# A change to a kernel

A Trainium2 kernel in Tile for eight cores. Each change is traced through the code before it is run; then its result is given, and at the end why.

## The inputs

From the reference program:

~~~python
D_MODEL = 1024
BATCH = 1
SEQ = 1024
DEPTH = 1
CHUNK = 64
HEAD_DIM = 64
PLE_DIM = 256
EPS = 1e-6
A_HEADS = 8
A_KV_HEADS = 2
A_GROUP = A_HEADS // A_KV_HEADS
A_WINDOW = 128
A_BAND_CHUNKS = A_WINDOW // CHUNK
A_WIDTH = A_HEADS * HEAD_DIM
A_QKV = (A_HEADS + 2 * A_KV_HEADS) * HEAD_DIM
B_HEADS = 16
B_HEAD_DIM = 64
B_WIDTH = B_HEADS * B_HEAD_DIM
B_GROUPS = 2
B_STATE = 128
B_CONV = 4
B_XBC = B_WIDTH + 2 * B_GROUPS * B_STATE
B_IN = B_WIDTH + B_XBC + B_HEADS
C_HEADS = 8
C_WIDTH = C_HEADS * HEAD_DIM
C_LEFT_CHUNKS = 8
C_BAND_CHUNKS = C_LEFT_CHUNKS + 1
C_REL_FUTURE = CHUNK - 1
C_REL_PAST = 256
C_REL_SIZE = C_REL_FUTURE + C_REL_PAST + 1
C_QKV = 3 * C_WIDTH
MIX_WIDTH = A_WIDTH + B_WIDTH + C_WIDTH
IN_WIDTH = A_QKV + B_IN + C_QKV
PEER_HEADS = 8
PEER_KEYS = 128
PEER_EXPERTS = PEER_KEYS * PEER_KEYS
PEER_KEY_DIM = 256
PEER_TOPK = 16
PEER_TOKEN_BLOCK = 128
kernel_name = "hybrid_stream_swa_ssd_chunkrel_peer"
~~~

The reference program's inputs, by name, type and shape, before any split over the cores:

~~~text
x: bfloat16 [1, 1024, 1024]
p: bfloat16 [1, 1, 1024, 256]
mix_norm: bfloat16 [1, 1024]
w_in: bfloat16 [1, 1024, 4880]
a_q_norm: bfloat16 [1, 64]
a_k_norm: bfloat16 [1, 64]
a_sinks: bfloat16 [1, 8]
a_out_norm: bfloat16 [1, 512]
b_conv_w: bfloat16 [1, 4, 1536]
b_conv_b: bfloat16 [1, 1536]
b_dt_bias: bfloat16 [1, 16]
b_a_log: bfloat16 [1, 16]
b_d: bfloat16 [1, 16]
b_out_norm: bfloat16 [1, 1024]
c_q_norm: bfloat16 [1, 64]
c_k_norm: bfloat16 [1, 64]
c_rel_bias: bfloat16 [1, 8, 320]
c_out_norm: bfloat16 [1, 512]
w_out: bfloat16 [1, 2048, 1024]
ffn_norm: bfloat16 [1, 1024]
peer_w_query: bfloat16 [1, 1024, 2048]
peer_sub_keys: bfloat16 [1, 8, 2, 128, 128]
peer_u: bfloat16 [1, 16384, 1024]
peer_v: bfloat16 [1, 16384, 1024]
ple_norm: bfloat16 [1, 1024]
ple_w_gate: bfloat16 [1, 1024, 1024]
ple_w_proj: bfloat16 [1, 256, 1024]
~~~

## The kernel

This version passes the check below. Parts that the changes do not touch are left out, as marked.

~~~python
import numpy as np
import concourse.bass as bass
from concourse import mybir
BF = mybir.dt.bfloat16
F32 = mybir.dt.float32
I32 = mybir.dt.int32
ACT = mybir.ActivationFunctionType
OP = mybir.AluOpType
AX = mybir.AxisListType
RG = [list(range(8))]
EPS = 1e-6
NEG = -30000.0
DUMP = None
def input_shard_spec():
    e = ("core_a", "core_b", "hbm")
    return {
        "p": (None, None, e, None),
        "a_sinks": (None, e),
        "b_dt_bias": (None, e),
        "b_a_log": (None, e),
        "b_d": (None, e),
        "c_rel_bias": (None, e, None),
        "peer_u": (None, e, None),
        "peer_v": (None, e, None),
    }
def _const_tables():
    m = np.arange(128)[:, None]
    c = np.arange(128)[None, :]
    f = lambda a: np.asarray(a, np.float32) * np.ones((128, 1), np.float32)
    ident = f(m == c)
    anti = f(m + c == 127)
    gt = f(m > c)
    le = f(m <= c)
    causal = f(np.where(c >= m, 0.0, NEG))
    ones = f(np.ones((128, 128)))
    blk = f((m // 64) == (c // 64))
    sel0 = f(c < 64)
    sel1 = f(c >= 64)
    iota = f(c)
    d0 = -np.abs(c - m).astype(np.float32)
    d1 = -np.abs(c - m + 128).astype(np.float32)
    msk0 = np.where((m >= 64) & (c < 64), NEG, 0.0)
    msk1 = np.where((m >= 64) & (c < 64), 0.0, NEG)
    c2 = np.arange(256)[None, :]
    wsel = f(c2 == 112 + m % 16)
    tabs = [ident, anti, gt, le, causal, ones, blk, sel0, sel1, iota, f(d0), f(d1), f(msk0), f(msk1), wsel[:, 0:128], wsel[:, 128:256]]
    return np.concatenate(tabs, axis=1).astype(np.float32)
def kernel(tc, ins, outs):
    nc = tc.nc
    V, S, G, T = nc.vector, nc.scalar, nc.gpsimd, nc.tensor
    out = outs[0]
    pid = nc.sync.partition_id()
    hi = pid // 4
    def dump(name, ap):
        if DUMP is not None and name in DUMP:
            d = nc.dram_tensor("dump_" + name, list(ap.shape), ap.dtype)
            nc.sync.dma_start(out=d[tuple(slice(None) for _ in ap.shape)], in_=ap)
    def bc(ap, axis, n):
        a = ap.unsqueeze(axis)
        sh = list(a.shape)
        sh[axis] = n
        return a.broadcast_to(sh)
    import contextlib
    es = contextlib.ExitStack()
    big = es.enter_context(tc.sbuf_pool(name="big", bufs=1))
    small = es.enter_context(tc.sbuf_pool(name="small", bufs=1))
    ps = es.enter_context(tc.psum_pool(name="ps", bufs=1))
    KB = 1024
    regions = {}
    def at(off, shape, dtype, name, bufs=1):
        return big.tile(shape, dtype, name=name, offset=int(off), bufs=bufs)
    class Bump:
        def __init__(self, lo, hi_):
            self.p, self.hi = lo, hi_
        def take(self, shape, dtype, bufs=1):
            n = int(np.prod(shape[1:])) * (2 if dtype == BF else 4)
            n = (n + 31) // 32 * 32
            o = self.p
            self.p += n * bufs
            assert self.p <= self.hi, (self.p, self.hi)
            return o
        def __call__(self, shape, dtype, name, bufs=1):
            return big.tile(shape, dtype, name=name, offset=self.take(shape, dtype, bufs), bufs=bufs)
        def ring(self, shape, dtype, name, bufs):
            o = self.take(shape, dtype, bufs)
            return lambda: big.tile(shape, dtype, name=name, offset=o, bufs=bufs)
    def p1(name):
        return ps.tile([128, 512], F32, name=name, tag="p1", bufs=4)
    def p2(name):
        return ps.tile([128, 1024], F32, name=name, tag="p2", bufs=2)
    NLE = "natural_log_exp_and_others"
    ET = mybir.EngineType
    mixs = contextlib.ExitStack()
    mixs.enter_context(tc.manual_schedule(engines={ET.Activation, ET.Pool, ET.SP}))
    ctab = small.tile([128, 16, 128], BF, name="ctab")
    cd = nc.inline_tensor(_const_tables(), name="ctab_dram")
    gmix = small.tile([128, 8], BF, name="gmix")
    G.dma_start(out=gmix[:], in_=ins["mix_norm"][0].rearrange("(k p) -> p k", p=128))
    G.dma_start(out=ctab[:].rearrange("p a b -> p (a b)"), in_=cd[:, :])
    ident, anti, gtm, lem, caus, ones, blk, sel0, sel1, iota = (ctab[:, i, :] for i in range(10))
    sels = [sel0, sel1]
    dist, amsk = ctab[:, 10:12, :], ctab[:, 12:14, :]
    eps_t = small.tile([128, 1], F32, name="eps_t")
    V.memset(eps_t[:], EPS)
    one_f = small.tile([1, 1], F32, name="one_f")
    V.memset(one_f[:], 1.0)
    onesm = small.tile([128, 128], BF, name="onesm")
    V.memset(onesm[:], 1.0)
    UT = at(0, [128, 8, 2048], BF, "UT")
    wO = at(64 * KB, [128, 8, 2, 1024], BF, "wO")
    mr = Bump(32 * KB, 64 * KB)
    mr2 = Bump(96 * KB, 128 * KB)
    mr3 = Bump(160 * KB, 184 * KB)
    def fixed(off, shape, dtype, name, bufs):
        return lambda: at(off, shape, dtype, name, bufs)
    f_sq = fixed(172 * KB, [128, 1024], BF, "sq", 2)
    f_qkr = fixed(176 * KB, [128, 1024], F32, "qkr", 2)
    f_P = mr.ring([128, 912], BF, "P", 2)
    f_PT = mr.ring([128, 7, 128], BF, "PT", 2)
    f_On = mr.ring([128, 128], BF, "On", 2)
    f_t1 = mr2.ring([128, 4, 128], F32, "t1", 2)
    xT = at(128 * KB, [128, 8, 1024], BF, "xT")
    wB = at(144 * KB, [128, 8, 768], BF, "wB")
# ... lines 124 to 126 left out
    def ldx(k):
        nc.sync.dma_start_transpose(out=xT[:, k, :], in_=x2[:, 128 * k:128 * k + 128])
    def wslice(dst, off, n):
        nc.sync.dma_start(out=dst, in_=wi[:, :, bass.ds(off, n)])
# ... lines 131 to 144 left out
    def colvec(name, src, n):
        t = small.tile([128, n], BF, name=name)
        G.dma_start(out=t[:], in_=src.rearrange("(k p) -> p k", p=128))
        return t
    cw = small.tile([128, 3, 4], BF, name="cw")
    cb = small.tile([128, 3], BF, name="cb")
# ... lines 151 to 156 left out
    gq = small.tile([128, 2], BF, name="gq")
# ... lines 158 to 160 left out
    hb = small.tile([128, 8], BF, name="hb")
# ... lines 162 to 167 left out
    slope = small.tile([128, 1], F32, name="slope")
# ... lines 169 to 173 left out
    fdr = nc.dram_tensor("fdr", [1, 576], BF)
    G.dma_start(out=fdr[:, :], in_=fext[:])
    HC = mr2([128, 5, 128], BF, "HC")
# ... lines 177 to 180 left out
    relc = small.tile([128, 1], BF, name="relc")
# ... lines 182 to 185 left out
    goac = small.tile([128, 8], BF, name="goac")
# ... lines 187 to 192 left out
    def cbuf(nm):
        t = mr([128, 1056], BF, nm)
        G.memset(t[:, 0:3], 0.0)
        return t
    xp, bp, cp = cbuf("xp"), cbuf("bp"), cbuf("cp")
    knA, knC = (mr([128, 1024], BF, "kn%d" % j) for j in range(2))
    wod = ins["w_out"][0]
    nc.sync.dma_start(out=wO[:, :, 0, :], in_=wod[512:1536, :].rearrange("(r p) d -> p r d", p=128))
    nc.sync.dma_start(out=wO[0:64, :, 1, :], in_=wod[0:512, :].rearrange("(r p) d -> p r d", p=64))
    nc.sync.dma_start(out=wO[64:128, :, 1, :], in_=wod[1536:2048, :].rearrange("(r p) d -> p r d", p=64))
    xown = small.tile([128, 1024], BF, name="xown")
    nc.sync.dma_start(out=xown[:], in_=x2[bass.ds(pid * 128, 128), :])
    U = ins["peer_u"][0]
    for k in range(8):
        nc.sync.dma_start_transpose(out=UT[:, k, :], in_=U[:, 128 * k:128 * k + 128])
    skT = small.tile([128, 16, 128], BF, name="skT")
# ... lines 209 to 215 left out
    G.memset(xd[:, :, 1, 0:64], 0.0)
    S.preload_act_table_set(NLE)
    dg = mr2([128, 12, 128], BF, "dg")
    ddg = small.tile([128, 128], BF, name="ddg")
    raw = {}
    ssx = p2("ssx")
    xpp = p2("xpp")
    bpp = [p1("bpp%d" % n) for n in range(2)]
    def proj(o, g, n, k):
        T.matmul(o, wB[:, k, 128 * g:128 * g + 128], xT[:, k, 512 * n:512 * n + 512], start=k == 0, stop=k == 7)
    for k in range(8):
        sq = f_sq()
        S.activation(sq[:], xT[:, k, :], ACT.Square)
        V.tensor_scalar(xT[:, k, :], xT[:, k, :], gmix[:, k:k + 1], None, OP.mult)
        for n in range(2):
            proj(xpp[:, 512 * n:512 * n + 512], 3, n, k)
        for n in range(2):
            proj(bpp[n][:], 4, n, k)
        for n in range(2):
            T.matmul(ssx[:, 512 * n:512 * n + 512], onesm[:], sq[:, 512 * n:512 * n + 512], start=k == 0, stop=k == 7)
    rB = mr([128, 1024], F32, "rB")
    for n in range(2):
        cl = slice(512 * n, 512 * n + 512)
        S.activation(rB[:, cl], ssx[:, cl], ACT.Ln, bias=eps_t[:], scale=1.0 / 1024)
        S.activation(rB[:, cl], rB[:, cl], ACT.Exp, scale=-0.5)
    gqf = small.tile([128, 2], F32, name="gqf")
    V.tensor_scalar(gqf[:, 0:1], gq[:, 0:1], 0.125, None, OP.mult)
    V.tensor_copy(gqf[:, 1:2], gq[:, 1:2])
    cbf = small.tile([128, 3], F32, name="cbf")
    V.tensor_copy(cbf[:], cb[:])
    hbf = small.tile([128, 8], F32, name="hbf")
    V.tensor_copy(hbf[:, 0:6], hb[:, 0:6])
    for i in range(3):
        for k in range(4):
            V.tensor_scalar(dg[:, 4 * i + k, :], ident, cw[:, i, k:k + 1], None, OP.mult)
    V.tensor_scalar(ddg[:], ident, hbf[:, 5:6], None, OP.mult)
    BA = small.tile([128, 2, 128], BF, name="BA")
    V.scalar_tensor_tensor(BA[:], dist, slope[:], amsk, OP.mult, OP.add)
    sinkc = small.tile([128, 1], BF, name="sinkc")
    V.tensor_copy(sinkc[:], hb[:, 4:5])
    identf = small.tile([128, 128], F32, name="identf")
    V.tensor_copy(identf[:], ident)
    qk_off = mr.p
    QQ, KK, zz = (mr([128, 1024], BF, nm) for nm in ("QQ", "KK", "zz"))
    def pgroup(dst, off, g):
        for n in range(2):
            pp = p1("proj")
            for k in range(8):
                proj(pp[:], g, n, k)
            V.tensor_tensor(dst[:, off + 512 * n:off + 512 * n + 512], pp[:], rB[:, 512 * n:512 * n + 512], OP.mult)
    for n in range(2):
        V.tensor_tensor(xp[:, 3 + 512 * n:515 + 512 * n], xpp[:, 512 * n:512 * n + 512], rB[:, 512 * n:512 * n + 512], OP.mult)
    for n in range(2):
        V.tensor_tensor(bp[:, 3 + 512 * n:515 + 512 * n], bpp[n][:], rB[:, 512 * n:512 * n + 512], OP.mult)
    pgroup(QQ, 0, 0)
    pgroup(KK, 0, 1)
    rTp = p1("rTp")
    for j in range(8):
        T.matmul(rTp[:, j:j + 1], rB[0:1, 128 * j:128 * j + 128], one_f[:], start=True, stop=True)
    rT = small.tile([128, 8], F32, name="rT")
    V.tensor_copy(rT[:], rTp[:, 0:8])
    def qknorm(i, src):
        sq = f_sq()
        sp = p2("qks")
        rr = f_qkr()
        for n in range(2):
            cl = slice(512 * n, 512 * n + 512)
            V.tensor_tensor(sq[:, cl], src[:, cl], src[:, cl], OP.mult)
            T.matmul(sp[:, cl], blk, sq[:, cl], start=True, stop=True)
            S.activation(rr[:, cl], sp[:, cl], ACT.Ln, bias=eps_t[:], scale=1.0 / 64)
            S.activation(rr[:, cl], rr[:, cl], ACT.Exp, scale=-0.5)
        for n in range(2):
            cl = slice(512 * n, 512 * n + 512)
            if i == 0:
                V.scalar_tensor_tensor(qn[:, cl], src[:, cl], gqf[:, i:i + 1], rr[:, cl], OP.mult, OP.mult)
            else:
                for j, t in enumerate((knA, knC)):
                    hp = slice(64 * j, 64 * j + 64)
                    V.scalar_tensor_tensor(t[hp, cl], src[hp, cl], gqf[hp, 1:2], rr[hp, cl], OP.mult, OP.mult)
    qn = mr([128, 1024], BF, "qn")
    VV = mr([128, 8, 128], BF, "VV")
    dtr = small.tile([128, 8, 2], F32, name="dtr")
    def vproj(j0):
        nj = min(3, 8 - j0)
        vp = p1("vp")
        vpv = vp[:, 0:390].rearrange("p (a b) -> p a b", a=3)
        for j in range(nj):
            for k in range(8):
                T.matmul(vpv[:, j, :], xT[:, k, 128 * (j0 + j):128 * (j0 + j) + 128], wV[:, k, :],
                         start=k == 0, stop=k == 7)
        rbc = rT[:, j0:j0 + nj]
        V.tensor_tensor(VV[:, j0:j0 + nj, :], vpv[:, 0:nj, 0:128], bc(rbc, 2, 128), OP.mult)
        V.tensor_tensor(dtr[:, j0:j0 + nj, :], vpv[:, 0:nj, 128:130], bc(rbc, 2, 2), OP.mult)
# ... lines 309 to 312 left out
    vproj(6)
    V.tensor_tensor(dtr[:], dtr[:], bc(hbf[:, 0:2], 1, 8), OP.add)
    ta = small.tile([128, 8, 2], F32, name="ta")
    V.tensor_scalar(ta[:], dtr[:], -1.0, None, OP.mult)
    V.tensor_tensor(ta[:], dtr[:], ta[:], OP.min)
    S.activation(ta[:], ta[:], ACT.Exp)
    S.activation(ta[:], ta[:], ACT.Ln, bias=1.0)
    dt = small.tile([128, 8, 2], F32, name="dt")
    V.scalar_tensor_tensor(dt[:], dtr[:], 0.0, ta[:], OP.max, OP.add)
    av = small.tile([128, 2], F32, name="av")
    S.activation(av[:], hbf[:, 2:4], ACT.Exp)
    da = small.tile([128, 2, 8], F32, name="da")
    V.scalar_tensor_tensor(da[:].rearrange("p h c -> p c h"), dt[:], -1.0, bc(av[:], 1, 8), OP.mult, OP.mult)
    dah = small.tile([128, 2, 8], BF, name="dah")
    dal = small.tile([128, 2, 8], BF, name="dal")
# ... lines 328 to 330 left out
    R = mr3([128, 2, 2, 8, 128], BF, "Rhl")
# ... lines 332 to 334 left out
    YA = mr2([128, 8, 128], BF, "YA")
    YB = mr2([128, 8, 128], BF, "YB")
    nmA = small.tile([128, 8], F32, name="nmA")
    nmC = small.tile([128, 8], F32, name="nmC")
    z2 = small.tile([128, 8, 2], F32, name="z2")
    rz = small.tile([128, 8, 2], F32, name="rz")
    Obk = {}
    def attn1(t):
        q0 = 128 * t
        qs = slice(q0, q0 + 128)
        lo = 0 if t > 0 else 128
        nk = min(t, 4) + 1
        k0 = 128 * (t - nk + 1)
        w = 128 * nk
        n0 = min(512, w)
        s = p2("s")
        T.matmul(s[:, 0:n0], qn[:, qs], knC[:, k0:k0 + n0], start=True, stop=False)
        if w > 512:
            T.matmul(s[:, 512:w], qn[:, qs], knC[:, k0 + 512:k0 + w], start=True, stop=False)
        for j in range(nk):
            T.matmul(s[:, 128 * j:128 * j + 128], HC[:, nk - 1 - j, :], anti, start=False, stop=j == min(3, nk - 1))
        T.matmul(s[:, 640 + lo:896], qn[:, qs], knA[:, q0 - 128 + lo:q0 + 128], start=w <= 512, stop=False)
        T.matmul(s[:, 896:897], ident, sinkc[:], start=False, stop=False)
        if t > 0:
            T.matmul(s[:, 640:768], BA[:, 1, :], ident, start=False, stop=False)
        T.matmul(s[:, 768:896], BA[:, 0, :], ident, start=False, stop=True)
        V.tensor_reduce(nmC[:, t:t + 1], s[:, 0:w], AX.X, OP.max, negate=True)
        V.tensor_reduce(nmA[:, t:t + 1], s[:, 640 + lo:897], AX.X, OP.max, negate=True)
        P = f_P()
        S.activation(P[:, 0:w], s[:, 0:w], ACT.Exp, bias=nmC[:, t:t + 1], accum_out=z2[:, t, 1:2])
        S.activation(P[:, 640 + lo:897], s[:, 640 + lo:897], ACT.Exp, bias=nmA[:, t:t + 1], accum_out=z2[:, t, 0:1])
        return P
    def attn2(t, P):
        lo = 0 if t > 0 else 128
        nk = min(t, 4) + 1
        V.reciprocal(rz[:, t, :], z2[:, t, :])
        pt = ps.tile([128, 7, 128], BF, name="pt", tag="p1", bufs=4)
        PT = f_PT()
        for j in range(nk):
            T.transpose(pt[:, j, :], P[:, 128 * j:128 * j + 128], ident)
        for j in range(5 + lo // 128, 7):
            T.transpose(pt[:, j, :], P[:, 128 * j:128 * j + 128], ident)
# ... lines 377 to 381 left out
    def attn3(t, PT):
# ... lines 383 to 386 left out
        O = Obk[0][:, 128 * (t % 2):128 * (t % 2) + 128]
        OT = Obk[0][:, 256:512].bitcast(BF)
# ... lines 389 to 396 left out
    def attn4(t, On, OT):
        T.transpose(OT[:, 128 * (t % 2):128 * (t % 2) + 128], On[:], ident)
        if t % 2 == 1:
            S.activation(YA[:, t - 1:t + 1, :], OT[:, 0:256].rearrange("p (a b) -> p a b", a=2), ACT.Copy)
    def conv(i, src, t):
        for n in range(2):
            cpz = p1("conv")
            for k in range(4):
                T.matmul(cpz[:], dg[:, 4 * i + k, :], src[:, 512 * n + k:512 * n + k + 512],
                         start=k == 0, stop=k == 3)
            S.activation(t[:, 512 * n:512 * n + 512], cpz[:], ACT.Silu, bias=cbf[:, i:i + 1])
    X, Bm, Cm = (mr2([128, 1024], BF, "sil%d" % i) for i in range(3))
    sz = mr2([128, 1024], BF, "sz")
    dte = small.tile([128, 2, 2, 8], F32, name="dte")
# ... lines 411 to 416 left out
    def bsteps():
        tot = p1("tot")
        T.matmul(tot[:, 0:16], gtm, dah[:].rearrange("p h c -> p (h c)"), start=True, stop=False)
        T.matmul(tot[:, 0:16], gtm, dal[:].rearrange("p h c -> p (h c)"), start=False, stop=True)
        T.matmul(tot[:, 16:32], ones, dah[:].rearrange("p h c -> p (h c)"), start=True, stop=False)
        T.matmul(tot[:, 16:32], ones, dal[:].rearrange("p h c -> p (h c)"), start=False, stop=True)
        S.activation(dte[:].rearrange("p a h c -> p (a h c)"), tot[:, 0:32], ACT.Exp)
        xtp = ps.tile([128, 1024], BF, name="xtp", tag="p1", bufs=4)
        for c in range(8):
            T.transpose(xtp[:, 128 * c:128 * c + 128], X[:, 128 * c:128 * c + 128], ident)
        btp = ps.tile([128, 1024], BF, name="btp", tag="p1", bufs=4)
        for c in range(8):
            T.transpose(btp[:, 128 * c:128 * c + 128], Bm[:, 128 * c:128 * c + 128], ident)
        xtv = xtp[:].rearrange("p (c h q) -> p c h q", c=8, h=2)
        for h in range(2):
# ... lines 432 to 438 left out
        for c0, nn in ((0, 4), (4, 3)):
            stp = p1("stp")
            for j in range(nn):
                c = c0 + j
                T.matmul(stp[:, 128 * j:128 * j + 128], bt[:, c, :], xe[:, c, :, :].rearrange("p h q -> p (h q)"), start=True, stop=True)
            for j in range(nn):
                c = c0 + j
                for h in range(2):
                    hs = slice(64 * h, 64 * h + 64)
                    V.scalar_tensor_tensor(St[:, c + 1, hs], St[:, c, hs], dte[:, 1, h, c:c + 1],
                                           stp[:, 128 * j + 64 * h:128 * j + 64 * h + 64], OP.mult, OP.add)
            yield
        S.activation(Sb[:, 1:8, :], St[:, 1:8, :], ACT.Copy)
        MT = mr3([128, 2, 8, 128], BF, "MT")
        for c0 in (0, 4):
            for h in range(2):
                sg = p1("sg")
                sgv = sg[:].rearrange("p (a b) -> p a b", b=128)
                T.matmul(sgv, gtm, R[:, 0, h, c0:c0 + 4, :], start=True, stop=False)
                T.matmul(sgv, gtm, R[:, 1, h, c0:c0 + 4, :], start=False, stop=False)
                T.matmul(sgv, ident, bc(caus, 1, 4), start=False, stop=True)
                S.activation(dec[:, h, c0:c0 + 4, :], sgv, ACT.Exp)
            cbp = p1("cbp")
            for c in range(4):
                cs = slice(128 * (c0 + c), 128 * (c0 + c) + 128)
                T.matmul(cbp[:, 128 * c:128 * c + 128], Bm[:, cs], Cm[:, cs], start=True, stop=True)
            for h in range(2):
                V.tensor_tensor(MT[:, h, c0:c0 + 4, :], cbp[:].rearrange("p (a b) -> p a b", b=128), dec[:, h, c0:c0 + 4, :], OP.mult)
            yield
            ep = p1("ep")
            epv = ep[:].rearrange("p (a b) -> p a b", b=128)
            for i, (h, l) in enumerate(((0, 0), (0, 1), (1, 0), (1, 1))):
                T.matmul(epv, sels[h], R[:, l, h, c0:c0 + 4, :], start=i == 0, stop=i == 3)
            S.activation(Ee[:, c0:c0 + 4, :], epv, ACT.Exp)
            yo = p1("yo")
            for c in range(4):
                cc_ = c0 + c
                cs = slice(128 * cc_, 128 * cc_ + 128)
                if cc_ > 0:
                    T.matmul(yo[:, 128 * c:128 * c + 128], Sb[:, cc_, :], Cm[:, cs], start=True, stop=True)
            t1 = f_t1()
            a0 = 1 if c0 == 0 else 0
            V.tensor_tensor(t1[:, a0:4, :], yo[:].rearrange("p (a b) -> p a b", b=128)[:, a0:4, :], Ee[:, c0 + a0:c0 + 4, :], OP.mult)
            yield
            yd = p1("yd")
            for c in range(4):
                cc_ = c0 + c
                cs = slice(128 * cc_, 128 * cc_ + 128)
                o = yd[:, 128 * c:128 * c + 128]
                T.matmul(o, ddg[:], X[:, cs], start=True, stop=False)
                T.matmul(o, xd[:, cc_, 0, :], MT[:, 0, cc_, :], start=False, stop=False)
                T.matmul(o, xd[:, cc_, 1, :], MT[:, 1, cc_, :], start=False, stop=True)
            ydv = yd[:].rearrange("p (a b) -> p a b", b=128)
            if a0:
                V.tensor_copy(t1[:, 0, :], ydv[:, 0, :])
            V.tensor_tensor(t1[:, a0:4, :], t1[:, a0:4, :], ydv[:, a0:4, :], OP.add)
            V.tensor_tensor(YB[:, c0:c0 + 4, :], t1[:], sz[:].rearrange("p (a b) -> p a b", b=128)[:, c0:c0 + 4, :], OP.mult)
            yield
    bs = bsteps()
    st = {}
    def step(t):
        if t + 1 < 8:
            st["P", t + 1] = attn1(t + 1)
        if t - 1 >= 0:
            attn4(t - 1, *st["O", t - 1])
        PT = attn2(t, st["P", t])
        st["PT"] = PT
    def step3(t):
        st["O", t] = attn3(t, st["PT"])
# ... lines 508 to 516 left out
    S.activation(sz[:], zz[:], ACT.Silu)
    S.preload_act_table_set(NLE)
    step3(1)
    wQ = at(128 * KB, [128, 8, 2048], BF, "wQ")
    nc.sync.dma_start(out=wQ[:], in_=ins["peer_w_query"][0].rearrange("(k p) n -> p k n", p=128))
    YRB = at(qk_off, [128, 8, 128], BF, "YRB")
    YRA = at(qk_off + 2 * KB, [128, 8, 128], BF, "YRA")
    ysq = at(36 * KB, [128, 2, 8, 128], BF, "ysq")
    yn = at(40 * KB, [128, 2, 8, 128], BF, "yn")
    rs = small.tile([128, 2, 128], F32, name="rs")
    h1 = small.tile([128, 1024], F32, name="h1")
    s1 = small.tile([128, 2], F32, name="s1")
    ss = small.tile([128, 1], F32, name="ss")
    hn = at(176 * KB, [128, 1024], BF, "hn")
    uT = at(178 * KB, [128, 8, 128], BF, "uT")
    def ynorm(g, YR):
        V.tensor_tensor(ysq[:, g], YR[:], YR[:], OP.mult)
        ns = p1("ns")
        for r in range(8):
            T.matmul(ns[:, 0:128], ones if g == 0 else blk, ysq[:, g, r, :], start=r == 0, stop=r == 7)
        S.activation(rs[:, g, :], ns[:, 0:128], ACT.Ln, bias=eps_t[:], scale=1.0 / (1024 if g == 0 else 512))
        S.activation(rs[:, g, :], rs[:, g, :], ACT.Exp, scale=-0.5)
        for r in range(8):
            V.scalar_tensor_tensor(yn[:, g, r, :], YR[:, r, :], (gob if g == 0 else goac)[:, r:r + 1], rs[:, g, :], OP.mult, OP.mult)
    with tc.collective(replica_groups=RG, shared_outs=[YRB[:], YRA[:]], sems=2) as cc:
        for t in range(2, 8):
            step(t)
            next(bs, None)
            step3(t)
            next(bs, None)
        incb = cc.remote_dma_broadcast_einops(YRB[:], YB[:], remote_sem=cc.sems[0], rearrange="R p S t -> S p R t")
        attn4(7, *st["O", 7])
        inca = cc.remote_dma_broadcast_einops(YRA[:], YA[:], remote_sem=cc.sems[1], rearrange="R p S t -> S p R t")
        cc.wait_inc(cc.sems[0], incb, acquire=[YRB[:]])
        ho = p2("ho")
        ynorm(0, YRB)
        for r in range(8):
            for n in range(2):
                T.matmul(ho[:, 512 * n:512 * n + 512], yn[:, 0, r, :], wO[:, r, 0, 512 * n:512 * n + 512], start=r == 0, stop=False)
        cc.wait_inc(cc.sems[1], inca, acquire=[YRA[:]])
    mixs.close()
    es.enter_context(tc.manual_schedule(engines={ET.PE, ET.DVE, ET.Activation, ET.Pool, ET.SP}))
    ynorm(1, YRA)
    for n in range(2):
        cl = slice(512 * n, 512 * n + 512)
        for r in range(8):
            T.matmul(ho[:, cl], yn[:, 1, r, :], wO[:, r, 1, cl], start=False, stop=r == 7)
        V.tensor_tensor(h1[:, cl], ho[:, cl], xown[:, cl], OP.add)
        S.activation(hn[:, cl], h1[:, cl], ACT.Square, accum_out=s1[:, n:n + 1])
    V.tensor_tensor(ss[:], s1[:, 0:1], s1[:, 1:2], OP.add)
    S.activation(ss[:], ss[:], ACT.Ln, bias=eps_t[:], scale=1.0 / 1024)
    S.activation(ss[:], ss[:], ACT.Exp, scale=-0.5)
    dump("h1", h1[:])
    XA = at(160 * KB, [128, 8, 8, 128], BF, "XA")
    with tc.collective(replica_groups=RG, shared_outs=[XA[:]], sems=2) as cc:
        incs = []
        for n in range(2):
            cl = slice(512 * n, 512 * n + 512)
            ks = slice(4 * n, 4 * n + 4)
            V.tensor_scalar(hn[:, cl], h1[:, cl], ss[:], None, OP.mult)
        for n in range(2):
            ks = slice(4 * n, 4 * n + 4)
            tp = ps.tile([128, 512], BF, name="tp", tag="p1", bufs=4)
            for k in range(4):
                T.transpose(tp[:, 128 * k:128 * k + 128], hn[:, 512 * n + 128 * k:512 * n + 128 * k + 128], ident)
            V.tensor_tensor(uT[:, ks, :], tp[:].rearrange("p (a b) -> p a b", b=128), bc(gffn[:, ks], 2, 128), OP.mult)
            incs.append(cc.remote_dma_broadcast_einops(XA[:, :, ks, :], uT[:, ks, :], remote_sem=cc.sems[n], repeat="R p k t -> S p R k t"))
        for n in range(2):
            cc.wait_inc(cc.sems[n], incs[n], acquire=[XA[:, :, 4 * n:4 * n + 4, :]])
    ii = small.tile([128, 128], I32, name="ii")
    G.iota(ii[:], [[1, 128]], base=0, channel_multiplier=0)
    qT = at(44 * KB, [128, 16, 128], BF, "qT")
    enc = at(48 * KB, [128, 16, 128], F32, "enc")
# ... lines 590 to 592 left out
    def query(gg):
        qp = p1("qp")
        for g in range(4):
            for k in range(8):
                T.matmul(qp[:, 128 * g:128 * g + 128], wQ[:, k, 128 * (4 * gg + g):128 * (4 * gg + g) + 128], uT[:, k, :],
                         start=k == 0, stop=k == 7)
        S.activation(qT[:, 4 * gg:4 * gg + 4, :], qp[:].rearrange("p (a b) -> p a b", b=128), ACT.Copy)
    def scores(gg):
        g0 = 4 * gg
        sp = p1("sc")
        for g in range(4):
            T.matmul(sp[:, 128 * g:128 * g + 128], qT[:, g0 + g, :], skT[:, g0 + g, :], start=True, stop=True)
# ... lines 605 to 623 left out
    def u_block(b):
        it, half = b // 2, b % 2
        pu = ps.tile([128, 512], F32, name="pu", tag="p1", bufs=4)
        puv = pu[:].rearrange("p (r t) -> p r t", r=4)
        for k in range(8):
            T.matmul(puv, UT[:, k, 128 * it:128 * it + 128], XAv[:, k, 4 * half:4 * half + 4, :], start=k == 0, stop=k == 7)
        S.activation(act[:, it, :, 4 * half:4 * half + 4, :], pu[:].rearrange("p (r q t) -> p q r t", r=4, q=8), ACT.Gelu)
# ... lines 631 to 638 left out
    code = rt([128, 8, 50], I32, "code")
# ... lines 640 to 645 left out
    for (a, na, nb) in ((0, 1, 16), (1, 1, 8), (2, 1, 5), (3, 1, 4), (4, 1, 3), (5, 3, 2), (8, 8, 1)):
        cand.append((o, na * nb, a, na, nb))
        o += na * nb
    def combos(dst, s1, s2, op):
        for (o, n, a, na, nb) in cand:
            V.tensor_tensor(dst[:, :, o:o + n].rearrange("p h (a b) -> p h a b", a=na),
                            bc(s1[:, :, a:a + na], 3, nb), bc(s2[:, :, 0:nb], 2, na), op)
    combos(cs_, tv[:, 0], tv[:, 1], OP.add)
    for h in range(8):
        V.max(b8[:, h, 0:8], cs_[:, h, :])
# ... lines 656 to 670 left out
    zs = small.tile([128, 8], F32, name="zs")
    V.tensor_reduce(zs[:], ee[:], AX.X, OP.add)
    V.reciprocal(zs[:], zs[:])
    V.tensor_scalar(zs[:], zs[:], 1.0 + 2.0 ** -9, None, OP.mult)
# ... lines 675 to 691 left out
    dump("ijg", ijg[:])
    ijp = p1("ijgT")
    for a in range(3):
        T.transpose(ijp[:, 128 * a:128 * a + 128], ijg[:, a, :], identf[:])
    ijT = small.tile([128, 3, 128], BF, name="ijT")
# ... lines 697 to 701 left out
    pt_ = small.tile([128, 256], BF, name="pt_")
    nc.sync.dma_start(out=pt_[:], in_=ins["p"][0, 0])
    iom = at(156 * KB, [128, 128, 16], BF, "iom")
    G.tensor_copy(iom[:], bc(iota, 2, 16))
    GR = at(96 * KB, [128, 8, 8, 16, 16], BF, "GR")
    ub = NU1
    def gmul(q, i0, i1):
        av_ = act[:, i0:i1, q, :, :]
        V.tensor_tensor(av_, av_, GR[:, q].rearrange("p r i t -> p i r t")[:, i0:i1], OP.mult)
    IA = 12
    with tc.collective(replica_groups=RG, shared_outs=[GR[:]], sems=8) as cc:
        incs = []
        for g in range(8):
            Aoh = at(128 * KB, [128, 128, 16], BF, "Aoh", 2)
            Boh = at(136 * KB, [128, 128, 16], BF, "Boh", 2)
            tsl = slice(16 * g, 16 * g + 16)
            V.tensor_tensor(Aoh[:], iom[:], bc(ijT[:, 0, tsl], 1, 128), OP.is_equal)
            V.tensor_tensor(Boh[:], iom[:], bc(ijT[:, 1, tsl], 1, 128), OP.is_equal)
            V.tensor_tensor(Boh[:], Boh[:], bc(ijT[:, 2, tsl], 1, 128), OP.mult)
            for _ in range(2 if g % 2 == 0 else 1):
                u_block(ub)
                ub += 1
            Gs = at(144 * KB, [128, 128, 16], BF, "Gs", 2)
            for t0 in (0, 8):
                pg = p2("pg")
                for j in range(8):
                    T.matmul(pg[:, 128 * j:128 * j + 128], Boh[:, :, t0 + j], Aoh[:, :, t0 + j], start=True, stop=True)
                S.activation(Gs[:, :, t0:t0 + 8], pg[:].rearrange("p (t i) -> p i t", t=8), ACT.Copy)
            incs.append(cc.remote_dma_broadcast_einops(
                GR[:, g], Gs[:].rearrange("p (s i) t -> p s i t", s=8), remote_sem=cc.sems[g],
                rearrange="R p S i t -> S p R i t"))
            if g > 0:
                cc.wait_inc(cc.sems[g - 1], incs[g - 1], acquire=[GR[:, g - 1]])
        cc.wait_inc(cc.sems[7], incs[7], acquire=[GR[:, 7]])
    for q in range(8):
        if ub < 32:
# ... lines 738 to 740 left out
    assert ub == 32
    wGt = at(160 * KB, [128, 8, 1024], BF, "wGt")
    nc.sync.dma_start(out=wGt[:], in_=ins["ple_w_gate"][0].rearrange("(k p) n -> p k n", p=128))
    pT = small.tile([128, 2, 128], BF, name="pT")
    pj = at(176 * KB, [128, 1024], BF, "pj")
    OB = at(0, [128, 8, 1024], BF, "OB")
    RR = at(178 * KB, [128, 1024], BF, "RR")
    h2 = at(128 * KB, [128, 1024], F32, "h2")
    h2b = at(132 * KB, [128, 1024], BF, "h2b")
    scr = at(134 * KB, [128, 1024], BF, "scr")
    gT = at(136 * KB, [128, 8, 128], BF, "gT")
    FO = at(138 * KB, [128, 2, 512], BF, "FO")
    FR = at(16 * KB, [128, 2, 8, 512], BF, "FR")
    s2 = small.tile([128, 2], F32, name="s2")
    s3 = small.tile([128, 1], F32, name="s3")
    RL = at(180 * KB, [128, 2, 1024], BF, "RL")
    wsel = ctab[:, 14:16, :].rearrange("p a b -> p (a b)")
    def tailA(p0, p1_, src):
        pp_ = slice(p0, p1_)
        for n in range(2):
            cl = slice(512 * n, 512 * n + 512)
            V.tensor_tensor(h2[pp_, cl], src[pp_, cl], h1[pp_, cl], OP.add)
            S.activation(h2b[pp_, cl], h2[pp_, cl], ACT.Copy)
        for n in range(2):
            cl = slice(512 * n, 512 * n + 512)
            S.activation(scr[pp_, cl], h2[pp_, cl], ACT.Square, accum_out=s2[pp_, n:n + 1])
        V.tensor_tensor(s3[pp_], s2[pp_, 0:1], s2[pp_, 1:2], OP.add)
        S.activation(s3[pp_], s3[pp_], ACT.Ln, bias=eps_t[pp_], scale=1.0 / 1024)
        S.activation(s3[pp_], s3[pp_], ACT.Exp, scale=-0.5)
    def tailT(p0, p1_):
        for n in range(2):
            tq = ps.tile([128, 512], BF, name="tq", tag="p1", bufs=4)
            for k in range(4):
                kk = 4 * n + k
                T.transpose(tq[:, 128 * k + p0:128 * k + p1_], h2b[p0:p1_, 128 * kk:128 * kk + 128], ident[p0:p1_, p0:p1_])
            V.tensor_copy(gT[:, 4 * n:4 * n + 4, p0:p1_], tq[:].rearrange("p (a b) -> p a b", b=128)[:, :, p0:p1_])
    def tailG(p0, p1_, cc, sems):
        pp_ = slice(p0, p1_)
        incs = []
        for n in range(2):
            cl = slice(512 * n, 512 * n + 512)
            gp = p1("gp")
            for k in range(8):
                T.matmul(gp[0:p1_, :], gT[:, k, 0:p1_], wGt[:, k, cl], start=k == 0, stop=k == 7)
            sg = at(140 * KB, [128, 512], F32, "sgm", 2)
            S.activation(sg[pp_], gp[pp_, :], ACT.Sigmoid, scale=s3[pp_])
            V.tensor_tensor(sg[pp_], sg[pp_], pj[pp_, cl], OP.mult)
            V.tensor_tensor(FO[pp_, n, :], sg[pp_], h2[pp_, cl], OP.add)
            incs.append(cc.remote_dma_broadcast_einops(FR[pp_, n], FO[pp_, n, :], remote_sem=sems[n], repeat="R p d -> S p R d"))
        return incs
    def fin(p0, p1_, n):
        nc.sync.dma_start(out=out[0, :, 512 * n:512 * n + 512].rearrange("(r p) d -> p r d", p=128)[p0:p1_], in_=FR[p0:p1_, n])
    NE = 96
    def vpiece(q):
        gmul(q, IA, 16)
        for n in range(2):
            po = p1("po")
            for i in range(16):
                T.matmul(po[:], act[:, i, q].rearrange("p r t -> p (r t)"), Vs[:, i, 512 * n:512 * n + 512],
                         start=i == 0, stop=i == 15)
            if n % 2:
                S.activation(OB[:, q, 512 * n:512 * n + 512], po[:], ACT.Copy)
            else:
                V.tensor_copy(OB[:, q, 512 * n:512 * n + 512], po[:])
            if q == 7 and n == 0:
                tailT(0, NE)
    for q in range(6):
        vpiece(q)
        with tc.collective(replica_groups=RG, shared_outs=[RR[16 * q:16 * q + 16, :]], shared_ins=[OB[:, q]], sems=1) as cc:
            inc = cc.remote_dma_broadcast_einops(RR[16 * q:16 * q + 16, :], OB[:, q], remote_sem=cc.sems[0],
                                                 reduce="R (S t) d -> S t d", sizes={"t": 16}, op=OP.add)
            cc.wait_inc(cc.sems[0], inc, acquire=[RR[16 * q:16 * q + 16, :]], acquire_for_writing=[OB[:, q]])
        if q == 2:
            ptp = ps.tile([128, 1024], BF, name="ptp", tag="p1", bufs=4)
            for k in range(2):
                T.transpose(ptp[:, 128 * k:128 * k + 128], pt_[:, 128 * k:128 * k + 128], ident)
            V.tensor_copy(pT[:], ptp[:, 0:256].rearrange("p (a b) -> p a b", b=128))
            for n in range(2):
                pp = p1("pjp")
                for k in range(2):
                    T.matmul(pp[:], pT[:, k, :], wP[:, k, 512 * n:512 * n + 512], start=k == 0, stop=k == 1)
                S.activation(pj[:, 512 * n:512 * n + 512], pp[:], ACT.Copy)
        if q == 3:
            for k in range(8):
                V.tensor_scalar(wGt[:, k, :], wGt[:, k, :], gple[:, k:k + 1], None, OP.mult)
    with tc.collective(replica_groups=RG, shared_outs=[RL[:], FR[:]], sems=6) as cc:
        incs = []
        hsum = p2("hsum")
        def send(q):
            incs.append(cc.remote_dma_broadcast_einops(RL[:, q - 6], OB[:, q], remote_sem=cc.sems[q - 6],
                                                       rearrange="R (S t) d -> S (R t) d", sizes={"t": 16}))
        def sums(q):
            for n in range(2):
                T.matmul(hsum[:, 512 * n:512 * n + 512], wsel[:, 112 - 16 * q:240 - 16 * q], RL[:, q - 6, 512 * n:512 * n + 512],
                         start=q == 6, stop=q == 7)
        vpiece(6)
        send(6)
        S.preload_act_table_set(NLE)
        tailA(0, NE, RR)
        vpiece(7)
        send(7)
        S.preload_act_table_set("sigmoid_and_others")
        for q in (6, 7):
            cc.wait_inc(cc.sems[q - 6], incs[q - 6], acquire=[RL[:, q - 6]])
        sums(6)
        ie = tailG(0, NE, cc, cc.sems[2:4])
        sums(7)
        S.preload_act_table_set(NLE)
        tailA(NE, 128, hsum)
        S.preload_act_table_set("sigmoid_and_others")
        tailT(NE, 128)
        il = tailG(NE, 128, cc, cc.sems[4:6])
        for n in range(2):
            cc.wait_inc(cc.sems[2 + n], ie[n], acquire=[FR[0:NE, n]])
        for n in range(2):
            cc.wait_inc(cc.sems[4 + n], il[n], acquire=[FR[NE:128, n]])
        for n in range(2):
            fin(0, NE, n)
        for n in range(2):
            fin(NE, 128, n)
    es.close()
~~~

## The check

Each version is built for the chip and then run in the instruction-level simulator with its race detector on. The run must end, and the outputs must be finite and agree with the reference within bounds. A version can fail by a data race, a semaphore race, a deadlock, NaN or inf, wrong values, a read of memory that it has not written, or a refusal by the build. The simulator fills memory that was never written with NaN and refuses most reads of bytes that still belong to an earlier tile. Tile gives a tile its slot at its first write; tiles of one tag take their slots in the order in which the code first writes them, while other ready work may be reordered; a deadlock over slots is found when the kernel is built.

## Change 1, to the kernel above

~~~diff
--- before.py
+++ after.py
@@ -43,7 +43,7 @@
     msk1 = np.where((m >= 64) & (c < 64), 0.0, NEG)
     c2 = np.arange(256)[None, :]
     wsel = f(c2 == 112 + m % 16)
-    tabs = [ident, anti, gt, le, causal, ones, blk, sel0, sel1, iota, f(d0), f(d1), f(msk0), f(msk1), wsel[:, 0:128], wsel[:, 128:256]]
+    tabs = [ident, anti, gt, le, causal, ones, blk, sel0, sel1, iota, f(d0), f(d1), f(msk0), f(msk1), wsel[:, 0:128], wsel[:, 128:256], blk / 512.0]
     return np.concatenate(tabs, axis=1).astype(np.float32)
 def kernel(tc, ins, outs):
     nc = tc.nc
@@ -92,7 +92,7 @@
     ET = mybir.EngineType
     mixs = contextlib.ExitStack()
     mixs.enter_context(tc.manual_schedule(engines={ET.Activation, ET.Pool, ET.SP}))
-    ctab = small.tile([128, 16, 128], BF, name="ctab")
+    ctab = small.tile([128, 17, 128], BF, name="ctab")
     cd = nc.inline_tensor(_const_tables(), name="ctab_dram")
     gmix = small.tile([128, 8], BF, name="gmix")
     G.dma_start(out=gmix[:], in_=ins["mix_norm"][0].rearrange("(k p) -> p k", p=128))
@@ -105,7 +105,7 @@
     one_f = small.tile([1, 1], F32, name="one_f")
     V.memset(one_f[:], 1.0)
     onesm = small.tile([128, 128], BF, name="onesm")
-    V.memset(onesm[:], 1.0)
+    V.memset(onesm[:], 1.0 / 1024)
     UT = at(0, [128, 8, 2048], BF, "UT")
     wO = at(64 * KB, [128, 8, 2, 1024], BF, "wO")
     mr = Bump(32 * KB, 64 * KB)
@@ -236,7 +236,7 @@
     rB = mr([128, 1024], F32, "rB")
     for n in range(2):
         cl = slice(512 * n, 512 * n + 512)
-        S.activation(rB[:, cl], ssx[:, cl], ACT.Ln, bias=eps_t[:], scale=1.0 / 1024)
+        S.activation(rB[:, cl], ssx[:, cl], ACT.Ln, bias=eps_t[:])
         S.activation(rB[:, cl], rB[:, cl], ACT.Exp, scale=-0.5)
     gqf = small.tile([128, 2], F32, name="gqf")
     V.tensor_scalar(gqf[:, 0:1], gq[:, 0:1], 0.125, None, OP.mult)
@@ -533,8 +533,8 @@
         V.tensor_tensor(ysq[:, g], YR[:], YR[:], OP.mult)
         ns = p1("ns")
         for r in range(8):
-            T.matmul(ns[:, 0:128], ones if g == 0 else blk, ysq[:, g, r, :], start=r == 0, stop=r == 7)
-        S.activation(rs[:, g, :], ns[:, 0:128], ACT.Ln, bias=eps_t[:], scale=1.0 / (1024 if g == 0 else 512))
+            T.matmul(ns[:, 0:128], onesm[:] if g == 0 else ctab[:, 16, :], ysq[:, g, r, :], start=r == 0, stop=r == 7)
+        S.activation(rs[:, g, :], ns[:, 0:128], ACT.Ln, bias=eps_t[:])
         S.activation(rs[:, g, :], rs[:, g, :], ACT.Exp, scale=-0.5)
         for r in range(8):
             V.scalar_tensor_tensor(yn[:, g, r, :], YR[:, r, :], (gob if g == 0 else goac)[:, r:r + 1], rs[:, g, :], OP.mult, OP.mult)
@@ -548,11 +548,11 @@
         attn4(7, *st["O", 7])
         inca = cc.remote_dma_broadcast_einops(YRA[:], YA[:], remote_sem=cc.sems[1], rearrange="R p S t -> S p R t")
         cc.wait_inc(cc.sems[0], incb, acquire=[YRB[:]])
-        ho = p2("ho")
+        ho = [p1("ho%d" % n) for n in range(2)]
         ynorm(0, YRB)
         for r in range(8):
             for n in range(2):
-                T.matmul(ho[:, 512 * n:512 * n + 512], yn[:, 0, r, :], wO[:, r, 0, 512 * n:512 * n + 512], start=r == 0, stop=False)
+                T.matmul(ho[n][:], yn[:, 0, r, :], wO[:, r, 0, 512 * n:512 * n + 512], start=r == 0, stop=False)
         cc.wait_inc(cc.sems[1], inca, acquire=[YRA[:]])
     mixs.close()
     es.enter_context(tc.manual_schedule(engines={ET.PE, ET.DVE, ET.Activation, ET.Pool, ET.SP}))
@@ -560,11 +560,11 @@
     for n in range(2):
         cl = slice(512 * n, 512 * n + 512)
         for r in range(8):
-            T.matmul(ho[:, cl], yn[:, 1, r, :], wO[:, r, 1, cl], start=False, stop=r == 7)
-        V.tensor_tensor(h1[:, cl], ho[:, cl], xown[:, cl], OP.add)
-        S.activation(hn[:, cl], h1[:, cl], ACT.Square, accum_out=s1[:, n:n + 1])
+            T.matmul(ho[n][:], yn[:, 1, r, :], wO[:, r, 1, cl], start=False, stop=r == 7)
+        V.tensor_tensor(h1[:, cl], ho[n][:], xown[:, cl], OP.add)
+        S.activation(hn[:, cl], h1[:, cl], ACT.Square, scale=1.0 / 32, accum_out=s1[:, n:n + 1])
     V.tensor_tensor(ss[:], s1[:, 0:1], s1[:, 1:2], OP.add)
-    S.activation(ss[:], ss[:], ACT.Ln, bias=eps_t[:], scale=1.0 / 1024)
+    S.activation(ss[:], ss[:], ACT.Ln, bias=eps_t[:])
     S.activation(ss[:], ss[:], ACT.Exp, scale=-0.5)
     dump("h1", h1[:])
     XA = at(160 * KB, [128, 8, 8, 128], BF, "XA")
@@ -761,12 +761,15 @@
             cl = slice(512 * n, 512 * n + 512)
             V.tensor_tensor(h2[pp_, cl], src[pp_, cl], h1[pp_, cl], OP.add)
             S.activation(h2b[pp_, cl], h2[pp_, cl], ACT.Copy)
+    def tailS(p0, p1_):
+        pp_ = slice(p0, p1_)
         for n in range(2):
             cl = slice(512 * n, 512 * n + 512)
-            S.activation(scr[pp_, cl], h2[pp_, cl], ACT.Square, accum_out=s2[pp_, n:n + 1])
+            S.activation(scr[pp_, cl], h2[pp_, cl], ACT.Square, scale=1.0 / 32, accum_out=s2[pp_, n:n + 1])
         V.tensor_tensor(s3[pp_], s2[pp_, 0:1], s2[pp_, 1:2], OP.add)
-        S.activation(s3[pp_], s3[pp_], ACT.Ln, bias=eps_t[pp_], scale=1.0 / 1024)
+        S.activation(s3[pp_], s3[pp_], ACT.Ln, bias=eps_t[pp_])
         S.activation(s3[pp_], s3[pp_], ACT.Exp, scale=-0.5)
+        S.preload_act_table_set("sigmoid_and_others")
     def tailT(p0, p1_):
         for n in range(2):
             tq = ps.tile([128, 512], BF, name="tq", tag="p1", bufs=4)
@@ -774,20 +777,19 @@
                 kk = 4 * n + k
                 T.transpose(tq[:, 128 * k + p0:128 * k + p1_], h2b[p0:p1_, 128 * kk:128 * kk + 128], ident[p0:p1_, p0:p1_])
             V.tensor_copy(gT[:, 4 * n:4 * n + 4, p0:p1_], tq[:].rearrange("p (a b) -> p a b", b=128)[:, :, p0:p1_])
-    def tailG(p0, p1_, cc, sems):
+    def tailM(p0, p1_, n):
+        gp = p1("gp")
+        for k in range(8):
+            T.matmul(gp[0:p1_, :], gT[:, k, 0:p1_], wGt[:, k, 512 * n:512 * n + 512], start=k == 0, stop=k == 7)
+        return gp
+    def tailF(p0, p1_, n, gp, cc, sem):
         pp_ = slice(p0, p1_)
-        incs = []
-        for n in range(2):
-            cl = slice(512 * n, 512 * n + 512)
-            gp = p1("gp")
-            for k in range(8):
-                T.matmul(gp[0:p1_, :], gT[:, k, 0:p1_], wGt[:, k, cl], start=k == 0, stop=k == 7)
-            sg = at(140 * KB, [128, 512], F32, "sgm", 2)
-            S.activation(sg[pp_], gp[pp_, :], ACT.Sigmoid, scale=s3[pp_])
-            V.tensor_tensor(sg[pp_], sg[pp_], pj[pp_, cl], OP.mult)
-            V.tensor_tensor(FO[pp_, n, :], sg[pp_], h2[pp_, cl], OP.add)
-            incs.append(cc.remote_dma_broadcast_einops(FR[pp_, n], FO[pp_, n, :], remote_sem=sems[n], repeat="R p d -> S p R d"))
-        return incs
+        cl = slice(512 * n, 512 * n + 512)
+        sg = at(140 * KB, [128, 512], F32, "sgm", 2)
+        S.activation(sg[pp_], gp[pp_, :], ACT.Sigmoid, scale=s3[pp_])
+        V.tensor_tensor(sg[pp_], sg[pp_], pj[pp_, cl], OP.mult)
+        V.tensor_tensor(FO[pp_, n, :], sg[pp_], h2[pp_, cl], OP.add)
+        return cc.remote_dma_broadcast_einops(FR[pp_, n], FO[pp_, n, :], remote_sem=sem, repeat="R p d -> S p R d")
     def fin(p0, p1_, n):
         nc.sync.dma_start(out=out[0, :, 512 * n:512 * n + 512].rearrange("(r p) d -> p r d", p=128)[p0:p1_], in_=FR[p0:p1_, n])
     NE = 96
@@ -806,6 +808,8 @@
                 tailT(0, NE)
     for q in range(6):
         vpiece(q)
+        if q == 0:
+            S.preload_act_table_set(NLE)
         with tc.collective(replica_groups=RG, shared_outs=[RR[16 * q:16 * q + 16, :]], shared_ins=[OB[:, q]], sems=1) as cc:
             inc = cc.remote_dma_broadcast_einops(RR[16 * q:16 * q + 16, :], OB[:, q], remote_sem=cc.sems[0],
                                                  reduce="R (S t) d -> S t d", sizes={"t": 16}, op=OP.add)
@@ -835,21 +839,26 @@
                          start=q == 6, stop=q == 7)
         vpiece(6)
         send(6)
-        S.preload_act_table_set(NLE)
         tailA(0, NE, RR)
+        tailS(0, NE)
         vpiece(7)
         send(7)
-        S.preload_act_table_set("sigmoid_and_others")
-        for q in (6, 7):
-            cc.wait_inc(cc.sems[q - 6], incs[q - 6], acquire=[RL[:, q - 6]])
+        cc.wait_inc(cc.sems[0], incs[0], acquire=[RL[:, 0]])
         sums(6)
-        ie = tailG(0, NE, cc, cc.sems[2:4])
+        ge = [tailM(0, NE, 0)]
+        cc.wait_inc(cc.sems[1], incs[1], acquire=[RL[:, 1]])
+        ie = [tailF(0, NE, 0, ge[0], cc, cc.sems[2])]
         sums(7)
+        tailA(NE, 128, hsum)
+        ge.append(tailM(0, NE, 1))
+        tailT(NE, 128)
+        ie.append(tailF(0, NE, 1, ge[1], cc, cc.sems[3]))
         S.preload_act_table_set(NLE)
-        tailA(NE, 128, hsum)
-        S.preload_act_table_set("sigmoid_and_others")
-        tailT(NE, 128)
-        il = tailG(NE, 128, cc, cc.sems[4:6])
+        tailS(NE, 128)
+        il = []
+        for n in range(2):
+            gl = tailM(NE, 128, n)
+            il.append(tailF(NE, 128, n, gl, cc, cc.sems[4 + n]))
         for n in range(2):
             cc.wait_inc(cc.sems[2 + n], ie[n], acquire=[FR[0:NE, n]])
         for n in range(2):
~~~

### Trace

1. The hunks in order.
- `tabs` gains `blk / 512.0`; `ctab` becomes `[128, 17, 128]` BF, 256 bytes more per partition.
- `onesm` is memset to 1/1024; the `rB` Ln loses its scale.
- `ynorm` uses `onesm[:]` or `ctab[:, 16, :]` and drops the scale in Ln.
- `ho` changes from one p2 tile to two p1 tiles; all its writes and reads follow.
- The Square into `hn` takes scale 1/32, and the Ln of `ss` loses 1/1024.
- `tailA` is split: `tailS` takes the statistic and ends with a sigmoid table preload.
- `tailG` is split into `tailM` (matmuls, returns `gp`) and `tailF` (sigmoid, product, sum, send).
- An NLE preload is added after `vpiece(0)`.
- The final collective is reordered: separate waits on sems 0 and 1, and tailM/tailF interleaved with sums, tailA and tailT.

2. Table layout. Does the 17th table shift anything? It is appended last, so indices 0 to 9, 10:12, 12:14 and 14:16 keep their content and `wsel = ctab[:, 14:16, :]` is unaffected. `cd` is 128 x 2176 and the destination rearranges to 17*128 = 2176, so the shapes agree. The load is issued from `G` with a float32 to bf16 cast, which is the queue where the Trainium skill's DMA page puts casts. 1/512 is a power of two and exact in bf16. The growth is 256 bytes, and the `small` total cannot be formed because many lines are left out.

3. Scales. For `rB`, ssx = sum(x^2)/1024, since 1/1024 is exact in bf16, and Ln(ssx + eps) is what scale 1/1024 gave before. Is `onesm` read anywhere else that needs 1.0? The printed readers are the ssx matmul and now `ynorm(0)`; `bsteps` uses `ones`, and `rTp` uses `one_f`. An unseen reader cannot be judged. For `ynorm`, g=0 sums 8*128 = 1024 entries with weight 1/1024. For g=1, `blk` sums 64 partitions over 8 r, so 512 entries with weight 1/512. `qknorm` still pairs the unscaled `blk` with 1/64. The Square computes (x/32)^2 = x^2/1024, because the activation applies scale before the function. `hn` receives that square only as scratch and is overwritten by the later `V.tensor_scalar(hn...)`. All means are unchanged.

4. `ho` in the p1 tag. p1 has four one-bank slots. First writes in code order near here are the last attention and bsteps tiles, then `ns` (g=0), `ho0`, `ho1`, `ns` (g=1), `tp`, `tp`. Could a slot wait close a cycle? `ho0` and `ho1` stay live until `V.tensor_tensor(h1[:, cl], ho[n][:], ...)`. With two held, two slots remain for `ns` and `tp`. `ns` of g=1 needs a slot whose last reader is earlier: attention output and OT are last read by `attn4(7)`'s Copy, which is written before `ho` and depends on nothing of `ho`. `ns` of g=0 is freed by its own Ln, also ahead. If `ns` g=1 reuses either, no cycle forms. After that, `tp` needs the release of `ns` g=1 or of `ho`, both read earlier in code.

5. Accumulation in `ho`. Each `ho[n]` is one full bank. r=0 has start=True per n, and r=1..7 and the g=1 matmuls have start=False with stop at r=7. `ns` opens its own group in another bank between them, so no start clears bits in a bank of `ho`. `ho[0]` is read by V after the stop of n=0 while PE writes `ho[1]`, a different bank. This is legal under the bank rule of the Trainium skill's PSUM page. The p2 tag loses a tile and gains nothing.

6. Activation tables. After `vpiece(0)` NLE is set; is a Gelu still to come? `assert ub == 32` stands before the tail, so all u_blocks are already issued on S. What follows on S is Copy in vpiece, `pj` and `tailA`, then Square, Ln, Exp in `tailS(0, NE)`, then the sigmoid preload. Next are the `po` Copy of vpiece(7), Sigmoid in tailF, the Copies of tailA(NE), Sigmoid again, the NLE preload, `tailS(NE, 128)` with its closing preload, and two Sigmoids. Each Ln/Exp has NLE and each Sigmoid has its set; copy is a filler function of every set.

7. `tailS(0, NE)` data. It reads `h2[0:96]`, written by `tailA(0, NE, RR)` just above it, and writes `s2`, `s3` on 0:96. `tailF(0, NE, 1)` reads `s3[0:96]` before `tailS(NE, 128)` writes 96:128, so the ranges are disjoint. V's `s3` sum needs S's two Squares, and S's Ln needs that sum; both queues reach these in the same order, and V's next work (`gmul` for q=7) stands behind it without anything upstream needing it.

8. Final collective, engine by engine.
- PE: sums(6), tailM(0,NE,0), sums(7), tailM(0,NE,1), tailT(NE), tailM(NE,0), tailM(NE,1).
- S: sigmoid 0, two `h2b` Copies, sigmoid 1, NLE, two Squares, Ln, Exp, sigmoid set, sigmoid, sigmoid.
- V: tailF0 product and sum, two hsum adds, two gT copies, tailF1 product and sum, the s3 sum, then the two last tailFs.

Does PE's tailT wait on something behind it? It needs `h2b[96:128]`, from S Copies that need V's adds, which need sums(7), ahead on PE. Sigmoid 1 needs tailM(0,NE,1), also ahead of tailT. V's gT copies need tailT, and V's tailF1 comes after; tailT does not need tailF1. No cycle is found.

9. p1 slots in the tail. From vpiece(7): po, tq, tq, po, ge0, ge1, tq, tq, gl0, gl1. In rotation, ge0 and ge1 follow po and tq slots that were released by their copies. The two late tq take the next two, whose readers are V's second tailT copy and S's `po` Copy, both earlier. gl0 waits for sigmoid 0 on `ge[0]` and gl1 for sigmoid 1 on `ge[1]`; neither sigmoid depends on gl. At most four are live.

10. gT regions. tailM(0,NE,1) reads columns 0:96, and tailT(NE) writes columns 96:128, so moving it after the hsum read changes no value. tailM(NE,128) reads 0:128, written by both tailT calls (0:96 during vpiece(7), 96:128 just before). `gp[0:96]` is written by the first pair and read at 0:96; `gp[0:128]` is written and 96:128 read by the last.

11. RL and semaphores. sums(6) reads `RL[:, 0]` after the wait on sems[0] with `incs[0]`. sums(7) reads `RL[:, 1]` after `cc.wait_inc(cc.sems[1], incs[1], acquire=[RL[:, 1]])`. Each semaphore keeps one stream: 0 and 1 for RL, 2 and 3 for `ie`, 4 and 5 for `il`, and `ie[n]`, `il[n]` are stored in order n. Both sends of RL precede either wait, so no core waits on a peer that waits before sending. The first FR send still follows both RL waits, and each `fin` comes after the acquires of FR.

12. hsum accumulation. sums(6) starts both banks of the p2 tile and sums(7) stops them; between them tailM's group runs in a p1 bank, so the bits survive. `tailA(NE, 128, hsum)` reads after sums(7). `sg` has two slots; its third use follows the V product that last reads the first.

13. Weighing. No fault follows from the printed lines. The riskiest new access is `ho` held in two p1 slots across `ynorm(1)`, closed by the V reads into `h1` and by the four slots of p1. Next is `ge[1]` held across tailT, closed by its sigmoid standing ahead of gl1. What remains is left-out lines reading `onesm` and the unseen total of `small`. The forecast is that the version passes.

Verdict before the run: it passes the check (chance of passing: 86 in 100).

### Result

The version passed the check.

## Why change 1 passed

A near version failed with a data race:

~~~text
concourse.bass_interp.WorkerRaceCondition: Worker process crashed during simulation: 1 (exit code 1), 5 (exit code 1), 6 (exit code 1), 7 (exit code 1), 8 (exit code 1)
Worker 1 raised bass_rust.RaceCondition: Multi-core race on RL_2058: prior op issued by core 5, current op issued by core 0 (detected on core 0)
READ(RL_2058) without proper synchronization with prior op WRITE(RL_2058) that updates collective_2_88 to 34, but this READ only waited on collective_2_88 >= 32.
[cut]
~~~

From that version to this one:

~~~diff
--- before.py
+++ after.py
@@ -844,8 +844,8 @@
         vpiece(7)
         send(7)
+        cc.wait_inc(cc.sems[0], incs[0], acquire=[RL[:, 0]])
         sums(6)
         ge = [tailM(0, NE, 0)]
-        for q in (6, 7):
-            cc.wait_inc(cc.sems[q - 6], incs[q - 6], acquire=[RL[:, q - 6]])
+        cc.wait_inc(cc.sems[1], incs[1], acquire=[RL[:, 1]])
         ie = [tailF(0, NE, 0, ge[0], cc, cc.sems[2])]
         sums(7)
~~~

The change splits the old loop of two waits and moves the second behind `sums(6)`. The easiest break was therefore a read of `RL` ahead of its own count. By default, as here, `cc.wait_inc` executes nothing and holds no engine; it makes later accesses to the buffers in `acquire=` wait for the count, and no earlier ones. So its place in the code relative to the reader decides the case; this rule is a settled fact of the tools.

Here `cc.wait_inc(cc.sems[0], incs[0], acquire=[RL[:, 0]])` stands before `sums(6)`, which reads `RL[:, q - 6]` at index 0. The wait on `cc.sems[1]` stands before `sums(7)`, which reads index 1.

In the near version both waits came after `sums(6)`, so its matmuls carried no wait for the sends of this collective. The message says so: core 5's write takes the semaphore to 34, while the read waited only for `>= 32`. One sender adds 2, so 34 is the first sender's step above 32; all eight senders would bring 48 (arithmetic, not run). What made the earlier 32 is not printed. The message names `RL_2058` but no instruction. Only `sums` reads `RL`, and `sums(7)` stood behind both waits in the near version too, so the reader is a `sums(6)` matmul.

On a chip. No chip run of this version is shown, and a pass in the simulator leaves that open.

The trace in hindsight. Step 11 decided it: each read of `RL` comes after the wait that acquires its half. Step 12 is false in "the V product that last reads the first": the last reader of `sg` is the sum into `FO`, `V.tensor_tensor(FO[pp_, n, :], sg[pp_], h2[pp_, cl], OP.add)`. Step 4 is false in "`tp` needs the release of `ns` g=1 or of `ho`": `ho0`, `ho1` and that `ns` hold at most three of four slots, so the first `tp` can take the fourth. Neither error reaches the verdict. The pass settles for the checker the doubts about the space of `small`, the p1 slots, and left-out lines that might read `onesm`; steps 2 and 3 left those open, and step 4's earlier attention tiles rested partly on left-out lines.

To carry over. When a change splits or moves `cc.wait_inc` calls, check for each read of a received buffer that the call whose `acquire=` names that slice stands before it in the code, because by default the call itself holds no engine and covers only later accesses.
